# A change to a kernel

A Trainium2 kernel in Tile. Each change is traced through the code before it is run; then its result is given, and at the end why.

## The inputs

From the reference program:

~~~python
D_MODEL = 1024
BATCH = 1
SEQ = 512
DEPTH = 1
HG_HEADS = 8
HG_DK = 128
HG_DV = D_MODEL // HG_HEADS
HG_CHUNK = 32
NSA_HEADS = 8
NSA_GROUPS = 2
NSA_REP = NSA_HEADS // NSA_GROUPS
NSA_DK = 128
NSA_DV = 128
CMP_BLOCK = 32
CMP_STRIDE = 16
CMP_HIDDEN = 128
SLC_BLOCK = 64
SLC_TOPK = 16
WINDOW = 512
Q_BLOCK = 64
FORCE_SCORE = 1e4
REL_BUCKETS = 32
REL_MAX_DIST = 128
N_GROUPS = 4
EXP_PER_GROUP = 8
N_EXPERTS = N_GROUPS * EXP_PER_GROUP
TOPK_IN_GROUP = 2
D_EXPERT = D_MODEL // 2
MOE_BLOCK = 128
ALPHA = (2 * DEPTH) ** 0.25
BETA = (8 * DEPTH) ** -0.25
SPLITS = (HG_HEADS * HG_DK, HG_HEADS * HG_DK, HG_HEADS * HG_DV, HG_HEADS * HG_DV,
          NSA_HEADS * NSA_DK,
          NSA_GROUPS * NSA_DK, NSA_GROUPS * NSA_DV,
          NSA_GROUPS * NSA_DK, NSA_GROUPS * NSA_DV,
          NSA_GROUPS * NSA_DK, NSA_GROUPS * NSA_DV,
          3 * NSA_HEADS, D_MODEL, D_MODEL)
D_IN = sum(SPLITS)
CHUNK = 64
N_MIXERS = 4
N_HEADS = 16
HEAD_DIM = D_MODEL // N_HEADS
def setup_inputs(seed=0):
    out = dict(first_inputs(seed))
    for name, value in second_inputs(seed + 1).items():
        if name != "x":
            out[name + "_2"] = value
    return out
def setup_inputs(seed=0):
    import zlib
    import numpy as np
    out = dict(_drawn_inputs(seed))
    spreads = {}
    factors = {'b_in': 5.6,
     'hg_lb_logits': 4.167,
     'hg_norm_w': 4.765,
     'cmp_pos_k': 8.0,
     'cmp_w1_k': 3.786,
     'cmp_b1_k': 64.0,
     'cmp_w2_k': 4.246,
     'cmp_pos_v': 6.76,
     'cmp_b1_v': 34.875,
     'rel_bias': 3.037,
     'router_grp_b': 22.815,
     'router_exp_b': 16.789}
    for name, (base, spread) in spreads.items():
        noise = np.random.default_rng([zlib.crc32(name.encode()), seed]).standard_normal(out[name].shape)
        drawn = base * np.exp(spread * noise) if base else spread * noise
        out[name] = __import__('jax').numpy.asarray(drawn.astype(out[name].dtype))
    for name, factor in factors.items():
        out[name] = (out[name] * factor).astype(out[name].dtype)
    return out
~~~

## The kernel

This version passes the check below. Parts that the changes do not touch are left out, as marked.

~~~python
import math
from contextlib import ExitStack
import numpy as np
import concourse.bass as bass
import concourse.tile as tile
from concourse import mybir
from concourse.masks import make_identity
F32 = mybir.dt.float32
F32R = mybir.dt.float32r
BF = mybir.dt.bfloat16
I32 = mybir.dt.int32
U8 = mybir.dt.uint8
# ... lines 13 to 42 left out
        return self.pool.tile([128, a, b], F32, tag="raw", name="raw", bufs=self.nraw)
    def load(self, a, b, src, queue=None):
        raw = self.raw(a, b)
# ... lines 46 to 49 left out
        hi = self.pool.tile([128, a, b], F32R, tag="whi", name="whi", bufs=self.nhi)
# ... lines 51 to 103 left out
NOV = 16
# ... lines 105 to 134 left out
def route_state(g, pool):
    nc = g.nc
    r = g.route = G()
    r.row = pool.tile([128, 2, 4], F32, name="row")
# ... lines 139 to 189 left out
    def tile(self, i, x, total, h2):
        g, pool, pp = self.g, self.work, self.pp
        nc = g.nc
        nc.gpsimd.dma_start(self.x1d[128 * i:128 * i + 128], x)
        t = pool.tile([128, 8, 128], F32, name="h2T", tag="h2T", bufs=1)
        for q in range(2):
            ps = pp.tile([128, 4, 128], F32, name="rt", tag=self.ptags[2], bufs=self.ptags[3])
            for k in range(4):
                nc.tensor.transpose(ps[:, k], x[:, 4 * q + k:1024:8], g.ident)
            nc.scalar.copy(t[:, 4 * q:4 * q + 4], ps)
        for k in range(8):
            nc.tensor.matmul(self.lps[:, i], t[:, k], self.w_r[:, k, 0:36], start=(k == 0), stop=(k == 7))
        mv = layer_norm(g, pool, x, total, self.sc2, self.sh2, h2, "h2")
        lg = self.lg[:, i]
        nc.vector.scalar_tensor_tensor(lg, self.uv[:, 0], mv[:, 0:1], self.lps[:, i], op0=ALU.mult, op1=ALU.add)
        nc.vector.scalar_tensor_tensor(lg, lg, mv[:, 1:2], self.uv[:, 1], op0=ALU.mult, op1=ALU.add)
def router(g, f, pp, ptag, pbufs):
# ... lines 207 to 219 left out
        oh = rp.tile([128, 4, n], F32, name=name + "oh")
# ... lines 221 to 233 left out
    for j, oh in enumerate((oh1, oh2)):
# ... lines 235 to 262 left out
    nc.vector.tensor_tensor(OH, OH, T[:, None].to_broadcast([128, 2, 4, 32]), op=ALU.mult)
    nc.vector.tensor_reduce(r.row, OH, axis=AX.X, op=ALU.add)
    def rest():
        nc.vector.tensor_copy(r.rowi, r.row)
        ge = rp.tile([128, 4, 4], F32, name="ge")
        nc.scalar.activation(ge, gd, AF.Exp)
        gs = rp.tile([128, 4], F32, name="gs")
        nc.vector.tensor_reduce(gs, ge, axis=AX.X, op=ALU.add)
        e2 = rp.tile([128, 4], F32, name="e2")
        nc.vector.tensor_tensor(e2, m2, m1, op=ALU.subtract)
        nc.scalar.activation(e2, e2, AF.Exp)
        den = rp.tile([128, 4], F32, name="den")
        nc.vector.scalar_tensor_tensor(den, e2, 1.0, gs, op0=ALU.add, op1=ALU.mult)
        nc.vector.reciprocal(r.c[:, 0], den)
        nc.vector.tensor_tensor(r.c[:, 1], r.c[:, 0], e2, op=ALU.mult)
        lt = rp.tile([128, NOV, 32], F32, name="lt")
        nc.vector.tensor_tensor(lt, cum[:, None, :].to_broadcast([128, NOV, 32]),
                                f.ib[:, :, None].to_broadcast([128, NOV, 32]), op=ALU.is_le)
        nc.vector.tensor_reduce(r.eb, lt, axis=AX.X, op=ALU.add)
        nc.vector.tensor_scalar(r.eb, r.eb, 31.0, None, op0=ALU.min)
        nx = rp.tile([128, 1], F32, name="nx")
        nc.vector.tensor_scalar(nx, cum[:, 31:32], -1.0, 0.0, op0=ALU.add, op1=ALU.max)
        nc.vector.tensor_copy(r.nov, nx)
    rest()
class Stream:
    def __init__(self, g, w1, w3, w2):
        self.g, self.w, self.raws, self.ring, self.n = g, (w1, w3, w2), {}, [], 0
    def add(self, pool, bufs):
        self.ring += [(pool, bufs)] * bufs
    def alloc(self, own=False):
        while True:
            pool, bufs = self.ring[self.n % len(self.ring)]
            self.n += 1
            if not (own and pool is self.g.ws.pool):
                break
        if pool is self.g.ws.pool:
            return self.g.ws.raw(4, 512)
        return pool.tile([128, 4, 512], F32, tag="xraw", name="xraw", bufs=bufs)
    def fetch(self, e, j):
        v = self.w[j][e].rearrange("(p h k) n -> h p (k n)", p=128, h=2)
        for h in range(2):
            t = self.alloc()
            self.g.nc.sync.dma_start(t.rearrange("p k n -> p (k n)"), v[h])
            self.raws[e, j, h] = t
def t2_early(g, pool, w1, w3, w2):
    st = g.stream = Stream(g, w1, w3, w2)
    st.add(pool, 6)
    st.add(g.ws.pool, g.ws.nraw)
    for e, j in ((0, 0), (0, 1), (1, 0), (0, 2)):
        st.fetch(e, j)
def t2_ahead(g):
    st = g.stream
    for n in (4, 1):
        st.add(g.es2.enter_context(g.tc.tile_pool(name="t2late%d" % n, bufs=1, side="right", reuse_waits="tile")), n)
    for e, j in ((1, 1), (2, 0), (1, 2)):
        st.fetch(e, j)
def t2(g, yscr, x1d, g2, ln2g_, ln2b_, ahead):
    nc, tc, ws, r, st = g.nc, g.tc, g.ws, g.route, g.stream
    alloc, raws, pre = st.alloc, st.raws, []
    es = g.es2
    with es:
        pp = es.enter_context(tc.tile_pool(name="t2p", bufs=1, space=PSUM))
        g.xs_.close()
        ee = es.enter_context(ExitStack())
        ep = ee.enter_context(tc.tile_pool(name="t2e", bufs=1))
        g2t = ep.tile([128, 512], F32, name="g2t")
        for nh in range(2):
            nc.gpsimd.dma_start(g2t[64 * nh:64 * nh + 64], AP(g2, 512 * nh, [[0, 64], [1, 512]]))
        def gather(nblk, base, between=None):
            n = nblk * 64
            rb = ep.tile([128, 2, 4], F32, name="rb", tag="rb", bufs=2)
            if isinstance(base, int):
                nc.vector.tensor_scalar(rb, r.row, float(-base), None, op0=ALU.add)
            else:
                nc.vector.tensor_scalar(rb, r.row, base, None, op0=ALU.subtract)
            oh = ep.tile([128, 4, 128], F32, name="oh", tag="oh", bufs=1)
            for i in range(4):
                o1 = ep.tile([128, 128], F32, name="o1", tag="o1", bufs=2)
                nc.vector.tensor_scalar(o1[:, :n], r.iot[:, :n], rb[:, 0, i:i + 1], None, op0=ALU.is_equal)
                last = nc.vector.scalar_tensor_tensor(oh[:, i, :n], r.iot[:, :n], rb[:, 1, i:i + 1], o1[:, :n],
# ... lines 343 to 349 stand in the diff
                    for i in range(4):
                        nc.tensor.matmul(ps[:, k * nblk:k * nblk + nblk], g.h2[:, i, 8 // nblk * s + k:1024:8], oh[:, i, :n],
                                         start=(i == 0), stop=(i == 3))
                hi, lo = (xg[:, 8 * s:8 * s + 8, q] for q in range(2))
# ... lines 354 to 360 stand in the diff
                hi, lo = pre.pop(0) if pre else ws.split(raw(j, h), 4, 512)
                for kk in range(4):
                    k = 4 * h + kk
                    s = xg[:, k, b].rearrange("p q n -> p (q n)")
                    nc.tensor.matmul(ps, s, hi[:, kk], start=(k == 0), stop=False)
                    nc.tensor.matmul(ps, s, lo[:, kk], start=False, stop=(k == 7))
            t = ep.tile([128, 512], F32, name="ab%d" % j, tag="ab%d" % j, bufs=2)
            nc.scalar.copy(t, ps)
            return t
        def act(a, b):
            gt = pp.tile([128, 2, 4, 64], F32, name="gt", tag="gt", bufs=1)
            for j, t in enumerate((a, b)):
                for f in range(4):
                    nc.tensor.matmul(gt[:, j, f], t[:, f:512:4], r.II, start=True, stop=True)
            sg = ep.tile([128, 4, 64], F32, name="sg", tag="sg", bufs=2)
            nc.scalar.activation(sg, gt[:, 0], AF.Silu)
            nc.vector.tensor_tensor(sg, sg, gt[:, 1], op=ALU.mult)
            return sg
        def down(sg, raw, store):
            y = ep.tile([128, 512], F32, name="y", tag="y", bufs=3)
            yp = pp.tile([128, 512], F32, name="yp", tag="yp", bufs=2)
            for h in range(2):
                w = raw(2, h)
                for ff in range(2):
                    f = 2 * h + ff
                    for nh in range(2):
                        nc.tensor.matmul(yp[64 * nh:64 * nh + 64], sg[:, f], w[:, ff, 512 * nh:512 * nh + 512],
                                         start=(f == 0), stop=(f == 3))
            nc.vector.tensor_tensor(y, yp, g2t, op=ALU.mult)
            store(y)
        def indirect_weights(ebcol, t=None):
            ixf = ep.tile([128, 2], F32, name="ixf", tag="ixf", bufs=2)
            nc.vector.tensor_scalar(ixf[:, 0:1], ebcol, 128.0, r.pidx, op0=ALU.mult, op1=ALU.add)
            nc.vector.tensor_scalar(ixf[:, 0:1], ixf[:, 0:1], 2.0, None, op0=ALU.mult)
            nc.vector.tensor_scalar(ixf[:, 1:2], ixf[:, 0:1], 1.0, None, op0=ALU.add)
            ix = ep.tile([128, 2], I32, name="ix", tag="ix", bufs=2)
            nc.vector.tensor_copy(ix, ixf)
            def one(j, h, t=t):
                t = alloc() if t is None else t
                wv = st.w[j].rearrange("e (p h k) n -> (e p h) (k n)", p=128, h=2)
                nc.gpsimd.indirect_dma_start(out=t.rearrange("p k n -> p (k n)"), out_offset=None, in_=wv,
                                             in_offset=bass.IndirectOffsetOnAxis(ap=ix[:, h:h + 1], axis=0))
# ... lines 403 to 412 stand in the diff
                if e is not None and (e, j, h) not in raws:
                    st.fetch(e, j)
                return shaped(j, raws.pop((e, j, h)))
            return get
        def feed(n):
            e = order[n]
# ... lines 419 to 425 stand in the diff
                return
            if b == 0:
                state["xg"][q + 1], state["step"] = gather(2, (e + 2) * 64)
            state["step"](b)
        def source(e):
            return (state["xg"][None], 0) if e is None else (state["xg"][e // 2], e % 2)
        def first(last):
            with tc.issue_after(last.ins):
                pre.extend(ws.split(raws.pop((0, 0, h)), 4, 512) for h in range(2))
        state["xg"][0], step = gather(2, 0, first)
        for k in range(2):
# ... lines 437 to 443 stand in the diff
                        raws[None, j, h] = one(j, h)
            b = up(*source(e), raw(e), 1)
            s_ = act(a, b)
            feed(n)
            if n + 1 < len(order):
                a = up(*source(order[n + 1]), raw(order[n + 1]), 0)
            down(s_, raw(e), store_at(2048 if e is None else e * 64))
        lnt = alloc(True).rearrange("p k n -> p (k n)")
        ln2g, ln2b = lnt[:, 0:1024], lnt[:, 1024:2048]
        for t, v in ((ln2g, ln2g_), (ln2b, ln2b_)):
            nc.sync.dma_start(t, AP(v, 0, [[0, 128], [1, 1024]]))
        xa = [alloc(True) for _ in range(2)]
        for q in range(2):
            nc.sync.dma_start(xa[q].rearrange("p k n -> p (k n)").rearrange("p (i n) -> p i n", i=2),
                              x1d[256 * q:256 * q + 256].rearrange("(i p) n -> p i n", p=128))
            nc.scalar.activation(xa[q], xa[q], AF.Copy, scale=2.0 ** 0.25)
        lraw = alloc(True)
        nrun = nc.values_load(r.nov[0:1, 0:1], min_val=0, max_val=NOV - 1)
        with tc.For_i(0, nrun, 1):
            nc.vector.tensor_scalar(r.obase, r.obase, 64.0, None, op0=ALU.add)
            ebn = ep.tile([128, NOV], F32, name="ebn", tag="ebn")
            nc.vector.tensor_copy(ebn[:, 0:NOV - 1], r.eb[:, 1:NOV])
            nc.vector.tensor_copy(r.eb[:, 0:NOV - 1], ebn[:, 0:NOV - 1])
            one = indirect_weights(r.eb[:, 0:1], lraw)
            xg, step = gather(1, r.obase)
            step(0)
            def store_dyn(y):
                iyf = ep.tile([128, 1], F32, name="iyf", tag="iyf")
                nc.vector.tensor_tensor(iyf, r.obase, r.pidx, op=ALU.add)
                nc.vector.tensor_scalar(iyf, iyf, 2.0, None, op0=ALU.mult)
                nc.vector.tensor_scalar(iyf[64:128], iyf[64:128], -127.0, None, op0=ALU.add)
                iy = ep.tile([128, 1], I32, name="iy", tag="iy")
                nc.vector.tensor_copy(iy, iyf)
                nc.gpsimd.indirect_dma_start(out=yscr.rearrange("r (h n) -> (r h) n", h=2),
                                             out_offset=bass.IndirectOffsetOnAxis(ap=iy, axis=0),
                                             in_=y, in_offset=None)
            def raw(j, h):
                return shaped(j, one(j, h))
            down(act(up(xg, 0, raw, 0), up(xg, 0, raw, 1)), raw, store_dyn)
        ee.close()
        x2 = g.h2
        with tc.tile_pool(name="t2f", bufs=1) as fp:
            dg = fp.tile([128, 2, 2, 128], F32, name="dgc")
            for j in range(2):
                for i in range(2):
                    nc.vector.tensor_scalar(dg[:, j, i], g.ident, r.c[:, j, 2 * i + 1:2 * i + 2], None, op0=ALU.mult)
            g.dg2 = []
            for i in range(4):
                a = xa[i // 2].rearrange("p k n -> p (k n)")[:, 1024 * (i % 2):1024 * (i % 2) + 1024]
                yy = []
                for j in range(2):
                    t = fp.tile([128, 1024], F32, name="fy", tag="fy", bufs=8)
                    nc.gpsimd.indirect_dma_start(out=t, out_offset=None, in_=yscr,
                                                 in_offset=bass.IndirectOffsetOnAxis(ap=r.rowi[:, j, i:i + 1], axis=0))
                    yy.append(t)
                tot = fp.tile([128, 2], F32, name="tot", tag="tot", bufs=4)
                if i % 2:
                    for nh in range(2):
                        s = slice(512 * nh, 512 * nh + 512)
                        ps = pp.tile([128, 512], F32, name="cps", tag="A", bufs=3)
                        for j in range(2):
                            nc.tensor.matmul(ps, dg[:, j, i // 2], yy[j][:, s], start=(j == 0), stop=(j == 1))
                        nc.vector.scalar_tensor_tensor(a[:, s], ps, 1.0, a[:, s], op0=ALU.mult, op1=ALU.add,
                                                       accum_out=tot[:, nh:nh + 1])
                else:
                    nc.vector.scalar_tensor_tensor(a, yy[0], r.c[:, 0, i:i + 1], a, op0=ALU.mult, op1=ALU.add)
                    nc.vector.scalar_tensor_tensor(a, yy[1], r.c[:, 1, i:i + 1], a, op0=ALU.mult, op1=ALU.add,
                                                   accum_out=tot[:, 0:1])
                layer_norm(g, fp, a, tot if i % 2 else tot[:, 0:1], ln2g, ln2b, x2[:, i], "l2")
                g.dg2.append(rms_diag(g, fp, x2[:, i], i, g.xpool, ("ljunk", 1)))
            ahead()
    return x2
HQ, HF, HI, HGT, NQ = 0, 1024, 2048, 3072, 4096
KC, VC, KS, VS, KW, VW, NG, MGH, MGN = 5120, 5376, 5632, 5888, 6144, 6400, 6656, 6680, 7704
def per_partition(g, cp, lp, pp, lists, name):
    nc = g.nc
    rows = sum(it[3] for it in lists)
    pt = cp.tile([128, rows], F32, name=name)
    t = lp.tile([128, 128], F32, name="ptr" + name)
    out, r = {}, 0
# ... lines 524 to 532 left out
class Ada:
    def __init__(self, g, pool, pp, ptag="pj", pbufs=3):
        self.g, self.pool, self.pp, self.ptag, self.pbufs = g, pool, pp, ptag, pbufs
        self.queue, self.rows, self.raw = [], 2, None
# ... lines 537 to 545 left out
        rows, raw = rows or self.rows, raw or self.raw
# ... lines 547 to 590 left out
    def row(self, w, s, v, h, b, dst, add, mul=None):
# ... lines 592 to 612 left out
def ada_first(ada, d, m, ca):
    q = []
    for n, v, add in (("g1", 2, 1.0), ("sc2", 4, 1.0), ("sh2", 3, 0.0), ("g2", 5, 1.0)):
        q += [ada.row(d.ada_w[0], ca, v, h, d.ada_b[0], getattr(m, n), add) for h in range(2)]
    return q
def ada_second(ada, d, m, vec, ca2, names):
    q = []
    for n in names:
        for h in range(2):
            c = slice(4 * h, 4 * h + 4)
            if n in ("gm", "gf"):
                v, k = {"gm": (2, 1), "gf": (5, 3)}[n]
                q.append(ada.row(d.ada_w_2[0], ca2, v, h, d.ada_b_2[0], getattr(m, n), 0.0, d.norm_g_2[0, k:k + 1]))
# ... lines 626 to 631 left out
def t1(g, d):
    nc, tc = g.nc, g.tc
    top = ExitStack()
    with top:
# ... lines 636 to 646 left out
        xp = ex.enter_context(tc.tile_pool(name="t1x", bufs=1))
# ... lines 648 to 666 left out
                         xp.tile([128, 4, 512], F32, name="xraw", tag="xraw", bufs=5))
# ... lines 668 to 678 left out
        for h in range(2):
            c = slice(4 * h, 4 * h + 4)
            step = ada.first(xp, ca, ((raws[4 * h:4 * h + 2], vec["sc1"][:, c], S1[:, c]),
                                      (raws[4 * h + 2:4 * h + 4], vec["sh1"][:, c], H1[:, c])))
            next(step)
# ... lines 684 to 691 left out
            next(step)
# ... lines 693 to 707 left out
        oh = xp.tile([33, 1024], F32, name="boh")
# ... lines 709 to 775 left out
        with tc.tile_pool(name="t1g", bufs=1) as gp:
# ... lines 777 to 793 left out
            nc.gpsimd.dma_start(g.yscr[2112:].rearrange("(p r) (a n) -> p (r a) n", p=120, n=512),
                                attm[0][0:120].rearrange("p a b -> p (a b)")[:, None, :].to_broadcast([120, 16, 512]))
            for pr in range(4):
# ... lines 797 to 805 left out
                for f in range(2):
# ... lines 807 to 823 left out
                    kv, p0 = kk.rearrange("p (t c s) -> p t c s", t=4, c=4), list(K.ap[0])
# ... lines 825 to 918 left out
        with tc.tile_pool(name="t1c", bufs=1) as cpo:
# ... lines 920 to 958 left out
            for br, (nm, col, w1, w2, pos, b1) in enumerate(cmps):
# ... lines 960 to 965 left out
                for f in range(2):
                    src = AP(kt, 512 * f, [list(kt.ap[0]), [1, 32], [16, 31]])
# ... lines 968 to 985 left out
        with tc.tile_pool(name="t1q", bufs=1) as qp:
# ... lines 987 to 993 left out
            for pr in range(4):
# ... lines 995 to 999 left out
                for f in range(2):
# ... lines 1001 to 1009 left out
                    nc.vector.tensor_tensor(sc, sp_, AP(W, 481, [list(W.ap[0]), [128, 4], [-16, 31]]), op=ALU.add)
# ... lines 1011 to 1062 left out
        with tc.tile_pool(name="t1mm", bufs=1) as tp_:
# ... lines 1064 to 1100 left out
def finish_t1(g, d, pp, mhi, mlo, em):
# ... lines 1102 to 1107 left out
    raw = [ws.load(8, 256, wo[:, :, 256 * c:256 * c + 256]) for c in range(3)]
    w = [ws.split(raw[c], 8, 256) for c in range(2)]
    g.es2 = ExitStack()
    early = g.es2.enter_context(tc.tile_pool(name="t2raw", bufs=1))
    xk = g.xs_.enter_context(tc.tile_pool(name="x1p", bufs=1))
    eq = ExitStack()
    xp = eq.enter_context(tc.tile_pool(name="x1q", bufs=1))
# ... lines 1115 to 1167 left out
def t3(g, x2, raws, w_qkv, w_o, w_in, w_out, out):
    nc, tc, ws, mod = g.nc, g.tc, g.ws, g.mod
    es = ExitStack()
    with es:
# ... lines 1172 to 1182 left out
        with tc.tile_pool(name="t3n", bufs=1) as np_:
# ... lines 1184 to 1377 left out
    oh = np.zeros((33, 1024), np.float32)
    oh[np.where(dist < 0, 32, b), np.arange(1024)] = 1
    return oh
def program(tc, d, out):
# ... lines 1382 to 1384 left out
    with tc.tile_pool(name="c", bufs=1) as cp, tc.tile_pool(name="w", bufs=1, side="right", reuse_waits="tile") as wp, \
            tc.tile_pool(name="dd", bufs=1, space=DRAM) as dp, ExitStack() as g.xo_:
# ... lines 1387 to 1390 left out
        g.yscr = dp.tile([(32 + NOV) * 64, 1024], F32, name="yscr")
# ... lines 1392 to 1400 left out
        x2 = t2(g, g.yscr, g.x1d, m.g2, d.ln2_g[0], d.ln2_b[0],
# ... lines 1402 to 1418 left out
~~~

## The check

Each version is built for the chip and then run in the instruction-level simulator with its race detector on. The run must end, and the outputs must be finite and agree with the reference within bounds. A version can fail by a data race, a semaphore race, a deadlock, NaN or inf, wrong values, a read of memory that it has not written, or a refusal by the build. The simulator fills memory that was never written with NaN and refuses most reads of bytes that still belong to an earlier tile. Tile gives a tile its slot at its first write; tiles of one tag take their slots in the order in which the code first writes them, while other ready work may be reordered; a deadlock over slots is found when the kernel is built. The race detector takes semaphore waits and drains, with what follows from them, as order. Queue order serves between TensorE's matmuls and transposes, except in the row-tile case below; on another engine it does not order a compute instruction's write after an earlier compute instruction's read, whatever the distance. It also counts as data races, when nothing orders them, two engines on one PSUM bank and 32-partition quadrant, reads included; two matmuls from different row tiles of one tiling mode into one bank and quadrant; and two Pool instructions in which different Q7 cores both read or both write the same 16 partitions, the cores being counted from each operand's start partition. A wait on an engine's compute instruction covers its earlier compute instructions. Most reads of SBUF or PSUM bytes last written under another tensor's name are refused, padding included.

## Change 1, to the kernel above

~~~diff
--- before.py
+++ after.py
@@ -343,7 +343,7 @@
                                                       op0=ALU.is_equal, op1=ALU.add)
             if between is not None:
                 between(last)
-            xg = ep.tile([128, 16, 2, 64], F32R, name="xg", tag="xg", bufs=2)
+            xg = ep.tile([128, 8 * nblk, 2, 64], F32R, name="xg", tag="xg%d" % nblk, bufs=nblk)
             def step(s):
                 ps = pp.tile([128, 8, 64], F32, name="gps", tag="gps", bufs=2)
                 for k in range(8 // nblk):
@@ -354,7 +354,7 @@
                 nc.scalar.copy(hi, ps)
                 with tc.issue_after(ws.last.ins) if pre else ExitStack():
                     nc.vector.tensor_tensor(lo, ps, hi.bitcast(F32), op=ALU.subtract)
-            return xg.rearrange("p (k b) q n -> p k b q n", b=nblk) if nblk == 2 else xg[:, 0:8, None], step
+            return xg.rearrange("p (k b) q n -> p k b q n", b=nblk) if nblk == 2 else xg[:, :, None], step
         def up(xg, b, raw, j):
             ps = pp.tile([128, 512], F32, name="A", tag="A", bufs=3)
             for h in range(2):
@@ -403,10 +403,11 @@
                 return t
             return one
         def store_at(row):
-            return lambda y: nc.gpsimd.dma_start(yscr[row:row + 64].rearrange("r (h n) -> h r n", h=2), y)
+            q = nc.scalar if row in (5 * 64, 6 * 64) else nc.gpsimd
+            return lambda y: q.dma_start(yscr[row:row + 64].rearrange("r (h n) -> h r n", h=2), y)
         def shaped(j, t):
             return t.rearrange("p (a b) n -> p a (b n)", b=2) if j == 2 else t
-        order = list(range(29)) + [None] + list(range(29, 32))
+        order = list(range(8)) + [None] + list(range(8, 32))
         state = {"xg": {}}
         def raw(e):
             def get(j, h):
@@ -419,7 +420,7 @@
             if e is None:
                 return
             q, b = e // 2, e % 2
-            if e == 28:
+            if e == 5:
                 state["xg"][None], step = gather(1, 2048)
                 step(0)
             if q == 15:
@@ -437,7 +438,7 @@
             step(k)
         a = up(*source(order[0]), raw(order[0]), 0)
         for n, e in enumerate(order):
-            if e == 28:
+            if e == 7:
                 one = indirect_weights(r.eb[:, 0:1])
                 for j in range(3):
                     for h in range(2):
~~~

### Trace

1. The hunks, in the diff's order.
- Hunk 1: `xg` becomes `[128, 8 * nblk, 2, 64]` with tag `xg2` (bufs 2) for pairs of experts and tag `xg1` (bufs 1) for the overflow block. Before, one tag `xg` had 2 slots. Pool `t2e`, SBUF.
- Hunk 2: the returned view for nblk 1 is `xg[:, :, None]` in place of `xg[:, 0:8, None]`.
- Hunk 3: the stores of rows 320 and 384 (experts 5 and 6) move from `nc.gpsimd` to `nc.scalar`. `order` puts `None` at index 8 in place of index 29.
- Hunk 4: `gather(1, 2048)` runs in `feed` of expert 5 in place of 28. Tags `rb`, `oh`, `o1`, `gps`, `xg1`.
- Hunk 5: `indirect_weights` and six `one(j, h)` loads run at expert 7 in place of 28. Tags `ixf`, `ix`, `xraw`, `raw`.

2. Shapes. For nblk 1 the tile is `[128, 8, 2, 64]`. `step(0)` writes `xg[:, 0:8, q]` for q 0 and 1, which is the whole tile. The view `xg[:, :, None]` has shape `[128, 8, 1, 2, 64]`, equal to the old one, and `up` reads `xg[:, k, 0]` for k 0..7. For nblk 2 the shape is 16, as before, and steps 0 and 1 write rows 0:8 and 8:16. Every byte read is written first under the name `xg`.

3. Slots of `xg2` and `xg1`, run by hand. `order` is 0..7, None, 8..31.
- Pair q+1 is first written in `feed` at e = 2q by `step(0)`, and needs the slot of pair q-1. The last reader of pair q-1 is `up(..., raw(e), 1)` at e = 2q-1, at least one trip earlier in code order.
- n=5, e=5: `xg1` is written by `step(0)`; then q=2, b=1 runs `state["step"](1)` for pair 3. The local `step` does not overwrite `state["step"]`, so pair 3 gets its second half.
- n=7, e=7: `feed` finishes pair 4; `a = up(source(None), 0)` reads `xg1`.
- n=8, None: `up` j=1 reads `xg1`, `feed` returns, `a = up(source(8))` reads pair 4, complete since n=7.
- n=9, e=8: pair 5 takes the slot of pair 3, last read at n=7.
- Last: e=28 starts pair 15, e=29 finishes it, e=30 and 31 return at `q == 15`.
Three `xg` tiles are live during e=6..7, and the separate tag supplies the third slot. In `For_i`, `gather(1, r.obase)` reuses `xg1`, whose earlier tile was last read at n=8. No slot cycle appears here.

4. Does the gather at e=5 block on `oh` (bufs 1)? `gather(2, 384)` at e=4 allocates `oh` for pair 3, and the closure `step` reads it: `nc.tensor.matmul(ps[...], g.h2[...], oh[:, i, :n], ...)`. `step(0)` runs at e=4, but `step(1)` runs at e=5, at the end of `feed`: `state["step"](b)`.
Order of code inside `feed(5)`:
- `gather(1, 2048)` allocates a new `oh` (call it B) and writes it by `scalar_tensor_tensor(oh[:, i, :n], ...)`.
- `step(0)` reads B on TensorE into a `gps` tile G1, then writes `xg1`.
- `state["step"](1)` reads the old `oh` (call it A, pair 3) on TensorE into a `gps` tile G2.
The tag `oh` has one slot. B gets it only when A is released, which is after the matmuls of pair 3's `step(1)`.

5. Why the passing code did not meet this: e=28 is even. At that point pair 14's `oh` had finished both steps (e=26, 27), so the order was overflow `oh`, its step, then `oh` of pair 15. Expert 5 is odd, so the new gather falls between the two steps of one `oh`.

6. Can reordering break the wait? Other ready work may be reordered, so the matmuls of pair 3's `step(1)` could run ahead of B's write if nothing holds them. They write G2, of tag `gps`: `ps = pp.tile([128, 8, 64], F32, name="gps", tag="gps", bufs=2)`. Two slots would hold G1 and G2 together, so the slot count is not the obstacle. The first-write order is: tiles of one tag are first written in the order in which the code writes them. The code writes G1 (overflow `step(0)`) before G2 (pair 3 `step(1)`). The chain is:
- G2's first write waits for G1's first write, by tag order.
- G1's first write is a matmul that reads B, so it waits for B's write.
- B's first write waits for the only `oh` slot, held by A.
- A is released after its last reader, the matmuls that write G2.
The first matmul into G2 reads `oh[:, 0, :n]` of A, so no part of A's reads escapes the chain. This is a closed cycle over slots, and such a cycle is found when the kernel is built.

7. The lines of `step` between the `ps` allocation and the matmul stand in the printed kernel: only `for k in range(8 // nblk):` and `for i in range(4):`. Nothing there copies A or writes `ps` earlier, so the cycle of step 6 stands on printed lines.

8. Remaining places. Space: `t2e` grows by one `xg1` slot, 8 × 2 × 64 × 4 = 4096 bytes a partition. The total cannot be formed because the other pools are in lines left out; a refusal for space is possible but not shown.

9. Stores on `nc.scalar`. `y` is F32 and `yscr` is F32, so there is no cast, and the Trainium skill, DMA: Bandwidth & Descriptors, allows a plain copy on the ACT queue as HWDGE. The source is `y` in SBUF, written by `tensor_tensor(y, yp, g2t)`, a dependency Tile tracks. Rows 320:384 and 384:448 are disjoint from the other stores, and the final `indirect_dma_start(..., in_=yscr)` names the whole tile, so Tile orders it after them.

10. Weight ring. The ring has 6 + `nraw` + 4 + 1 entries if `t2_ahead` has added its pools. At n=7, two raws of (7,0) are already consumed, six loads for None are allocated, then (7,1) and (7,2) follow, two each. The six None tiles are read at n=7 and n=8, after (7,1) and partly after (7,2). That is the same allocation pattern relative to consumption as at e=28, though the ring phase differs, and `nraw` is set in lines left out, so this count stays open. `r.eb` is written in `rest()` before `t2` and changed only inside `For_i`, so `r.eb[:, 0:1]` has the same value at e=7. The store at row 2048 is unchanged.

11. Weighing. The cycle B → A → G2 → G1 → B follows from `bufs=1` on `oh`, the odd expert 5, and the first-write order of tag `gps`. It does not depend on data or timing. A space refusal from the extra 4096 bytes could also arise at build, but no printed total supports it. The weight ring is an open, lesser risk of the same kind. The forecast is a deadlock over slots, reported at build.

Verdict before the run: it deadlocks (chance of passing: 7 in 100).

### Result

The version deadlocked.

~~~text
DeadlockException: Deadlock detected!
Tile oh_7657 (needed by I-7660, InstTensorScalarPtr from kernel.py::342) is waiting for a slot of tag 'oh' (without tag= or offset=, a tile's tag is its name) of pool 't2e' (bufs=1); all of that tag's slots are held by oh_7516.
Tile o1_7664 (needed by I-7665, InstTensorScalarPtr from kernel.py::341) is waiting for a slot of tag 'o1' (without tag= or offset=, a tile's tag is its name) of pool 't2e' (bufs=2); all of that tag's slots are held by o1_7658, o1_7661.
Tile rb_8221 (needed by I-8222, InstTensorScalarPtr from kernel.py::335) is waiting for a slot of tag 'rb' (without tag= or offset=, a tile's tag is its name) of pool 't2e' (bufs=2); all of that tag's slots are held by rb_7655, rb_7831.
Tile whi_7871 (needed by I-7873, InstActivation from kernel.py::52) is waiting for a slot of tag 'whi' (without tag= or offset=, a tile's tag is its name) of pool 'w' (bufs=4); all of that tag's slots are held by whi_7746, whi_7750, whi_7801, whi_7805.
Tile xraw_8120 (needed by I-8121, InstDMACopy from kernel.py::305) is waiting for a slot of tag 'xraw' (without tag= or offset=, a tile's tag is its name) of pool 't2late4' (bufs=4); all of that tag's slots are held by xraw_7867, xraw_7954, xraw_8058, xraw_8060.
Tile xraw_8122 (needed by I-8123, InstDMACopy from kernel.py::305) is waiting for a slot of tag 'xraw' (without tag= or offset=, a tile's tag is its name) of pool 't2late1' (bufs=1); all of that tag's slots are held by xraw_7869.
Tile xraw_8171 (needed by I-8172, InstDMACopy from kernel.py::305) is waiting for a slot of tag 'xraw' (without tag= or offset=, a tile's tag is its name) of pool 't2raw' (bufs=6); all of that tag's slots are held by xraw_7907, xraw_7909, xraw_7927, xraw_7931, xraw_7935, xraw_7939.
[cut]
~~~

## Why change 1 failed

Another version passed the same check. Against the failing version:

~~~diff
--- before.py
+++ after.py
@@ -403,11 +403,10 @@
                 return t
             return one
         def store_at(row):
-            q = nc.scalar if row in (5 * 64, 6 * 64) else nc.gpsimd
-            return lambda y: q.dma_start(yscr[row:row + 64].rearrange("r (h n) -> h r n", h=2), y)
+            return lambda y: nc.gpsimd.dma_start(yscr[row:row + 64].rearrange("r (h n) -> h r n", h=2), y)
         def shaped(j, t):
             return t.rearrange("p (a b) n -> p a (b n)", b=2) if j == 2 else t
-        order = list(range(8)) + [None] + list(range(8, 32))
+        order = list(range(29)) + [None] + [29, 30, 31]
         state = {"xg": {}}
         def raw(e):
             def get(j, h):
@@ -420,7 +419,7 @@
             if e is None:
                 return
             q, b = e // 2, e % 2
-            if e == 5:
+            if e == 28:
                 state["xg"][None], step = gather(1, 2048)
                 step(0)
             if q == 15:
@@ -438,7 +437,7 @@
             step(k)
         a = up(*source(order[0]), raw(order[0]), 0)
         for n, e in enumerate(order):
-            if e == 7:
+            if e == 28:
                 one = indirect_weights(r.eb[:, 0:1])
                 for j in range(3):
                     for h in range(2):
~~~

The fault is `if e == 5:` in `feed`. Expert 5 is odd, so `gather(1, 2048)` is traced between the two steps of pair 3. `gather(2, (e + 2) * 64)` at e = 4 writes an `oh` tile that `state["step"](b)` reads again at the end of `feed` for e = 5. The code gives tag `oh` `bufs=1`, so the overflow gather's `scalar_tensor_tensor(oh[:, i, :n], ...)` waits for that slot. The message reports this wait: oh_7657 waits on oh_7516, likely the overflow tile and pair 3's tile.

The deciding rule is Tile's: tiles of one tag are first written in the order of the code. The overflow `gps` tile, whose matmuls read the new `oh`, comes before the `gps` tile of pair 3's `step(1)`, the last reader of the old `oh`. Each waits for the other. The message does not print this closing edge; it follows from the code. The waits on `o1`, `rb`, `whi` and `xraw` likely pile up behind it.

The repair's `if e == 28:` in `feed` cures it. Pair 14's `oh` has both steps traced at e = 26 and 27, so the single slot passes to the overflow gather, then to pair 15. The restored `order` keeps `None` after that gather.

On a chip. The build stops while the instructions are being ordered, so no program exists and nothing reaches a chip.

The trace in hindsight. Steps 4 to 6 decided it: the single `oh` slot, the odd expert 5, and the first-write order of tag `gps`. The message confirms the wait on `oh`; the `gps` edge is not in the part printed. 

Step 8 left space open: the passing version keeps `xg1` and its 4096 bytes, so space is not at fault. Step 10 rested on `nraw` in left-out lines. The `xraw` waits are likely consequences, so the ring at `e == 7` stays unsettled, not run without the cycle. Step 9's `nc.scalar` stores are absent from the passing version and also not run.

To carry over. When a call that allocates a `bufs=1` tile is moved to another loop trip, check whether a deferred closure still has to read the previous tile of that tag. If it does, check whether that reader writes a tag whose first-write order puts it behind a user of the new tile.
